# A change to a kernel

A Trainium2 kernel in raw Bass. Each change is traced through the code before it is run; then its result is given, and at the end why.

## The inputs

From the reference program:

~~~python
D_MODEL = 1024
BATCH = 1
SEQ = 512
DEPTH = 2
MLA_HEADS = 8
Q_LORA = 384
KV_LORA = 256
QK_NOPE = 64
QK_ROPE = 32
QK_HEAD = QK_NOPE + QK_ROPE
V_HEAD = 64
MLA_WIDTH = MLA_HEADS * V_HEAD
ROPE_BASE = 10000.0
Q_BLOCK = 128
POOL_WINDOWS = (2, 4, 8, 16)
POOL_GROUPS = len(POOL_WINDOWS)
POOL_WIDTH = 512
POOL_GC = POOL_WIDTH // POOL_GROUPS
N_BRANCHES = 2
IN_SPLITS = (Q_LORA, KV_LORA, QK_ROPE, POOL_WIDTH, N_BRANCHES * D_MODEL)
IN_WIDTH = sum(IN_SPLITS)
PEER_HEADS = 8
N_KEYS = 128
N_EXPERTS = N_KEYS * N_KEYS
PEER_KEY_DIM = 256
PEER_HALF = PEER_KEY_DIM // 2
PEER_TOPK = 16
PEER_CHUNK = 128
RMS_EPS = 1e-6
kernel_name = "hybrid_mla_pool_peer_encoder"
_drawn_inputs = setup_inputs
def setup_inputs(seed: int = 0) -> dict:
    key = jax.random.key(seed)
    ks = jax.random.split(key, 24)
    f32 = jnp.float32
    def nrm(k, shape, scale):
        return jax.random.normal(k, shape, f32) * scale
    def gain(k, shape):
        return 1.0 + 0.1 * jax.random.normal(k, shape, f32)
    L = DEPTH
    x = jax.random.normal(ks[0], (BATCH, SEQ, D_MODEL), f32)
    offsets = jax.random.randint(ks[1], (BATCH, 1), 0, 4096, dtype=jnp.int32)
    positions = jnp.arange(SEQ, dtype=jnp.int32)[None, :] + offsets
    return {
        "x": x,
        "positions": positions,
        "norm1_g": gain(ks[2], (L, D_MODEL)),
        "w_in": nrm(ks[3], (L, D_MODEL, IN_WIDTH), D_MODEL ** -0.5),
        "q_lora_g": gain(ks[4], (L, Q_LORA)),
        "kv_lora_g": gain(ks[5], (L, KV_LORA)),
        "w_uq": nrm(ks[6], (L, Q_LORA, MLA_HEADS * QK_HEAD), Q_LORA ** -0.5),
        "w_ukv": nrm(ks[7], (L, KV_LORA, MLA_HEADS * (QK_NOPE + V_HEAD)), KV_LORA ** -0.5),
        "q_head_g": gain(ks[8], (L, QK_HEAD)),
        "k_head_g": gain(ks[9], (L, QK_HEAD)),
        "w_o_mla": nrm(ks[10], (L, MLA_WIDTH, D_MODEL), MLA_WIDTH ** -0.5),
        "pool_w": nrm(ks[11], (L, POOL_GROUPS, POOL_GC, POOL_GC), POOL_GC ** -0.5),
        "pool_scale": gain(ks[12], (L, POOL_WIDTH)),
        "w_pool_out": nrm(ks[13], (L, POOL_WIDTH, D_MODEL), POOL_WIDTH ** -0.5),
        "gate_bias": nrm(ks[14], (L, N_BRANCHES, D_MODEL), 0.1),
        "w_out": nrm(ks[15], (L, D_MODEL, D_MODEL), D_MODEL ** -0.5),
        "norm2_g": gain(ks[16], (L, D_MODEL)),
        "peer_wq": nrm(ks[17], (L, D_MODEL, PEER_HEADS * PEER_KEY_DIM), D_MODEL ** -0.5),
        "peer_keys": nrm(ks[18], (L, PEER_HEADS, 2, N_KEYS, PEER_HALF), PEER_HALF ** -0.5),
        "peer_u": nrm(ks[19], (L, N_EXPERTS, D_MODEL), D_MODEL ** -0.5),
        "peer_v": nrm(ks[20], (L, N_EXPERTS, D_MODEL), PEER_HEADS ** -0.5),
    }
def setup_inputs(seed=0):
    import zlib
    import numpy as np
    out = dict(_drawn_inputs(seed))
    spreads = {}
    factors = {}
    for name, (base, spread) in spreads.items():
        noise = np.random.default_rng([zlib.crc32(name.encode()), seed]).standard_normal(out[name].shape)
        drawn = base * np.exp(spread * noise) if base else spread * noise
        out[name] = __import__('jax').numpy.asarray(drawn.astype(out[name].dtype))
    for name, factor in factors.items():
        out[name] = (out[name] * factor).astype(out[name].dtype)
    return out
~~~

## The kernel

This version passes the check below. Parts that the changes do not touch are left out, as marked.

~~~python
from contextlib import ExitStack
import numpy as np
import concourse.bass as bass
from concourse import mybir
ACT = mybir.ActivationFunctionType
ALU = mybir.AluOpType
AX = mybir.AxisListType.X
F32 = mybir.dt.float32
F32R = mybir.dt.float32r
U32 = mybir.dt.uint32
I32 = mybir.dt.int32
BF16 = mybir.dt.bfloat16
P = 128
LAYERS = 2
SEQ = 512
D = 1024
TT = SEQ // P
KD = D // P
HEADS, NOPE, ROPE, VH = 8, 64, 32, 64
QK = NOPE + ROPE
HALF = ROPE // 2
Q_LORA, KV_LORA = 384, 256
QT_, KVT = Q_LORA // P, KV_LORA // P
GROUPS = 4
PAD = 8
NK = 128
TOPK = 16
CANDS = TOPK + (TOPK - 1) * TOPK // 2
PH = 8
EPS = 1e-6
J_C, J_P, J_KPE, J_UQ, J_UKV, J_POOL, J_WPO = 0, 5, 9, 10, 13, 15, 16
J_GATE, J_WO, J_WOUT, J_WQ, J_U = 20, 36, 40, 48, 64
JOBS = J_U + NK
FILLED = 64
FIRST = 30
V_N1, V_N2, V_QG, V_KVG, V_PS, V_GB, V_QH, V_KH, V_ALL = 0, 8, 16, 19, 21, 25, 41, 42, 43
TB = 64
NTB = SEQ // TB
PER = dict(
    vectors_loaded=16, keys_loaded=16, block_loaded0=16 * JOBS // 2, block_loaded1=16 * JOBS // 2,
    high_part=JOBS, low_part=JOBS, block_used=JOBS, squares_summed=2, variance_inverted=2, rms_ready=2,
    rows_normed=4, norm_transposed=2 * KD, norm_high=2 * KD, norm_low=2 * KD, taken_by_act=40,
    taken_by_dve=10, latent_squared=5, latent_summed=1, latent_variance=1, latent_rms=1, kpe_taken=1, kpe_transposed=1, window_means=1,
    pool_high=4, pool_low=4, qkv_product=8, qkv_taken=8, heads_variance=1, heads_rms=1, head_sliced=8,
    head_transposed=8, head_high=8, head_low=8, gate_applied=16, head_scores=32, head_max=32, head_exp=32, probs_transposed=32,
    probs_taken=32, head_output=8, head_stored=8, attn_transposed=4, attn_high=4, attn_low=4, mix_full=8,
    mix_high=8, key_scores=16, key_scores_taken=16, best_shifted=1, best_exp=1, choice_ready=1,
    choice_transposed=3, onehots_ready=64, routed=128, routing_taken=128, routing_stored0=64,
# ... lines 49 to 53 left out
STARTS = dict(low_part=2, block_used=4, residual_added=7, weighted=4, v_low=2, head_stored=1, key_scores=2,
              key_scores_taken=2, routing_stored0=1, routing_stored1=1, output_product=9, gelu_done=2,
              routed=3, routing_taken=2, gate_applied=2)
def program(nc, x, pos, inv_freq, ident, edge, vecs, stream, peer_keys, peer_u, peer_v, out):
    route = nc.dram_tensor("route_dram", [NTB, P, NK, TB], F32, kind="Internal").ap()
    gelus = nc.dram_tensor("gelu_dram", [FILLED, P, SEQ], F32, kind="Internal").ap()
    ctx = ExitStack()
    with ctx:
        def sb(name, shape, dt=F32):
            return ctx.enter_context(nc.sbuf_tensor(name, shape, dt))
        X = sb("X", [P, TT, D])
        XH = sb("XH", [P, KD, SEQ], F32R)
        XL = sb("XL", [P, KD, SEQ], F32R)
        RAW = sb("RAW", [P, 2, 1024])
        RH = sb("RH", [P, 4, 1024], F32R)
        RL = sb("RL", [P, 4, 1024], F32R)
        IDN = sb("IDN", [P, P])
        IOTA = sb("IOTA", [P, P])
        IOTA4 = sb("IOTA4", [P, P, 4], BF16)
        ONES = sb("ONES", [P, 1])
        ROOT = sb("ROOT", [P, 1])
        EDGE = sb("EDGE", [P, GROUPS, 2, PAD])
        VEC = sb("VEC", [P, V_ALL])
        COS = sb("COS", [P, TT, HALF])
        SIN = sb("SIN", [P, TT, HALF])
        NRM = sb("NRM", [P, 3, TT])
        CN = sb("CN", [P, 3, 8])
        HGB = sb("HGB", [P, 2 * KD])
        GQS = sb("GQS", [P, 1])
        size = 116 * 1024
        sb("arena", [P, size // 4])
        start = nc.sbuf_base - size
        def at(name, offset, shape, dt=F32):
            n = 4
            for s in shape[1:]:
                n *= s
            assert offset + n <= size, name
            return nc.alloc_sbuf_tensor_at(name, shape, dt, offset=start + offset)
        K = 1024
        CH = at("CH", 0, [P, 5, SEQ], F32R)
        CL = at("CL", 10 * K, [P, 5, SEQ], F32R)
        SQT = at("SQT", 0, [P, TT * HEADS, QK])
        ROT = at("ROT", 12 * K, [P, 4, TT * HEADS * HALF])
        PR = at("PR", 0, [P, TT, SEQ])
        PT = at("PT", 8 * K, [P, TT, SEQ])
        XS = at("XS", 20 * K, [P, TT, D])
        MIXH = at("MIXH", 20 * K, [P, GROUPS, SEQ], F32R)
        MIXL = at("MIXL", 28 * K, [P, GROUPS, SEQ], F32R)
        O = at("O", 20 * K, [P, TT, SEQ])
        QH = at("QH", 28 * K, [P, SEQ], F32R)
        KH = at("KH", 30 * K, [P, SEQ], F32R)
        QL = at("QL", 16 * K, [P, SEQ], F32R)
        KL = at("KL", 18 * K, [P, SEQ], F32R)
        GATE = at("GATE", 36 * K, [P, 2, SEQ])
        QSL = at("QSL", 32 * K, [P, TT, QK])
        KSL = at("KSL", 32 * K + 1536, [P, TT, QK])
        SMALL = at("SMALL", 35 * K, [P, 256])
        RQ = SMALL[:, 0:32].rearrange("p (t h) -> p t h", t=TT)
        RK = SMALL[:, 32:64].rearrange("p (t h) -> p t h", t=TT)
        NMX = SMALL[:, 64:68]
        RSM = SMALL[:, 68:72]
        RIN = SMALL[:, 72:76]
        KPS = SMALL[:, 76:80]
        ROTC = at("ROTC", 52 * K, [P, 4, TT, HALF])
        PADDED = at("PADDED", 36 * K, [P, GROUPS, SEQ + 2 * PAD])
        WA = at("WA", 36 * K + 8448, [P, SEQ + 2 * PAD])
        WB = at("WB", 36 * K + 10560, [P, SEQ + 2 * PAD])
        KV = at("KV", 52 * K, [P, TT, D])
        YH = at("YH", 36 * K, [P, GROUPS, SEQ], F32R)
        YL = at("YL", 44 * K, [P, GROUPS, SEQ], F32R)
        OH = at("OH", 52 * K, [P, GROUPS, SEQ], F32R)
        OL = at("OL", 60 * K, [P, GROUPS, SEQ], F32R)
        SQC = at("SQC", 68 * K, [P, 5, SEQ])
        GAB = at("GAB", 68 * K, [P, 2 * KD, SEQ])
        Q = at("Q", 100 * K, [P, TT, HEADS, QK])
        T2 = at("T2", 100 * K, [P, 2, SEQ])
        KPE = at("KPE", 112 * K, [P, TT, ROPE])
        KPT = at("KPT", 114 * K, [P, SEQ])
        KEYS = at("KEYS", 0, [P, 2 * PH * NK])
        QF = at("QF", 8 * K, [P, 2, SEQ])
        SW = at("SW", 12 * K, [P, TT, NK])
        CAND = at("CAND", 14 * K, [P, TT, CANDS])
        CW = at("CW", 18 * K, [P, TT, CANDS])
        EQ = at("EQ", 22 * K, [P, TT, TOPK, TOPK])
# ... lines 138 to 143 left out
        JHL = at("JHL", 32 * K, [P, 2, TT, TOPK], U32)
        JF = at("JF", 32 * K + 512, [P, 2, TT, TOPK])
        J8 = at("J8", 42 * K, [P, TT, TOPK])
        BV = at("BV", 33 * K, [P, TT, P])
        GW = at("GW", 35 * K, [P, TT, P])
        BS = at("BS", 37 * K, [P, 2, TT * PH])
        I1 = at("I1", 38 * K, [P, TT, P])
        I2 = at("I2", 40 * K, [P, TT, P])
        STAGE = [at(f"STAGE{s}", 32 * K * s, [P, NK, TB]) for s in range(2)]
        IT = at("IT", 64 * K, [P, 5, SEQ], BF16)
        REST = at("REST", 69 * K, [P, 2, SEQ])
        OA = at("OA", 73 * K, [P, 2, 2, P, 4], BF16)
        OE = at("OE", 77 * K, [P, 2, P, 4], BF16)
        OB = at("OB", 88 * K, [P, 2, 3, 2, P, 4], BF16)
        VRAW = at("VRAW", 0, [P, 2, D])
        VHI = at("VHI", 8 * K, [P, 4, D], F32R)
        VLO = at("VLO", 24 * K, [P, 4, D], F32R)
        GC = at("GC", 40 * K, [P, 2, NTB, 2, TB])
        GEL = at("GEL", 48 * K, [P, 2, SEQ])
        GS = at("GS", 80 * K, [P, 4, SEQ])
        GB = at("GB", 88 * K, [P, 2, 2, SEQ])
        WF = at("WF", 52 * K, [P, 2, SEQ])
        WHI = at("WHI", 56 * K, [P, 4, SEQ], F32R)
        WLO = at("WLO", 64 * K, [P, 4, SEQ], F32R)
        PS = ctx.enter_context(nc.psum_tensor("PS", [P, 8, 512], F32))
        sems = {n: ctx.enter_context(nc.semaphore(n)) for n in PER}
        passed = ctx.enter_context(nc.semaphore("passed"))
        mix_low = ctx.enter_context(nc.semaphore("mix_low"))
        const_in = ctx.enter_context(nc.semaphore("const_in"))
        iota_made = ctx.enter_context(nc.semaphore("iota_made"))
        trig_arg = ctx.enter_context(nc.semaphore("trig_arg"))
        trig_made = ctx.enter_context(nc.semaphore("trig_made"))
        stored = ctx.enter_context(nc.semaphore("stored"))
        S = type("Sems", (), sems)
        def count(layer, name, n):
            return layer * PER[name] + n + STARTS.get(name, 0)
        def apart(engine):
            engine.sem_inc(passed, 1)
        block = ctx.enter_context(nc.Block())
        @block.sync
        def _(sp):
# ... lines 185 to 189 left out
            with sp.Fori(0, LAYERS) as l:
                def load_block(src, slot):
                    sp.dma_start(RAW[:, slot, :], src).then_inc(sems[f"block_loaded{slot}"], 16)
# ... lines 193 to 198 left out
                def load_query(n, q, slot):
                    sp.wait_ge(S.low_part, count(l, "low_part", n - 1))
                    load_block(stream[l, J_WQ + q], slot)
                def load_experts(n, c, slot):
                    sp.wait_ge(S.low_part, count(l, "low_part", n - 1))
                    load_block(peer_u[l, c], slot)
                def store_gelu(f, slot):
                    sp.wait_ge(S.gelu_done, count(l, "gelu_done", f + 1))
                    sp.dma_start(gelus[f], GS[:, slot, :]).then_inc(sems[f"gelu_stored{slot}"], 16)
# ... lines 208 to 216 left out
                def query_and_experts(i, k):
                    n = 44 + 12 * i + 3 * k
                    load_query(n, 4 * i + k, 3 * k % 2)
                    for m in range(2):
                        f = 8 * i + 2 * k + m - 4
                        load_experts(n + 1 + m, f, (3 * k + 1 + m) % 2)
                        store_gelu(f - 4, (2 * k + m) % 4)
# ... lines 224 to 233 left out
                def store_routing(b, s):
                    sp.wait_ge(S.routing_taken, count(l, "routing_taken", 16 * b + 16))
                    sp.dma_start(route[b], STAGE[s][:]).then_inc(sems[f"routing_stored{s}"], 16)
# ... lines 237 to 260 left out
                for s in range(4):
                    sp.wait_ge(sems[f"gelu_stored{s}"], count(l, f"gelu_stored{s}", 256))
                    apart(sp)
                def position(it, q, last=False):
                    pair, new = q // 2, q // 2 % 2
# ... lines 266 to 291 left out
        def _(pe):
            pe.wait_ge(iota_made, 1)
            pe.wait_ge(const_in, 80)
            with pe.Fori(0, LAYERS) as l:
                def passes(acc, sh, sl, mh, ml, first, last):
                    pe.matmul(acc, sh, mh, start=first, stop=False)
                    pe.matmul(acc, sh, ml, start=False, stop=False)
                    return pe.matmul(acc, sl, mh, start=False, stop=last)
                def by_columns(bank, slot, ks=range(KD), norm=None):
                    for k in ks:
                        if norm is not None:
                            pe.wait_ge(S.norm_low, count(l, "norm_low", KD * norm + k + 1))
                        w = slice(k * P, (k + 1) * P)
                        m = passes(PS[:, bank, :], RH[:, slot, w], RL[:, slot, w], XH[:, k, :], XL[:, k, :],
                                   k == 0, k == KD - 1)
                    return m
                def transpose_norm(n):
                    pe.wait_ge(S.rows_normed, count(l, "rows_normed", 2 * n + 2))
                    for k in range(KD):
                        if k >= 4:
                            pe.wait_ge(S.norm_low, count(l, "norm_low", KD * n + k - 3))
                        for t in range(TT):
                            m = pe.transpose(PS[:, k % 4, t * P:(t + 1) * P], XS[:, t, k * P:(k + 1) * P], IDN[:])
                        m.then_inc(S.norm_transposed, 1)
                transpose_norm(0)
                for j in range(J_C, J_P):
                    if j >= 2:
                        pe.wait_ge(S.taken_by_dve, count(l, "taken_by_dve", j - 1))
                    pe.wait_ge(S.low_part, count(l, "low_part", j + 1))
                    by_columns(4 if j == 0 else 2 * (j % 2), j % 4, norm=0 if j == 0 else None).then_inc(S.block_used, 1)
                for j in range(J_P, J_KPE):
                    pe.wait_ge(S.taken_by_dve, count(l, "taken_by_dve", min(j - 1, 5)))
                    if j >= 7:
                        pe.wait_ge(S.taken_by_act, count(l, "taken_by_act", j - 6))
                    pe.wait_ge(S.low_part, count(l, "low_part", j + 1))
                    by_columns(2 * (j % 2), j % 4).then_inc(S.block_used, 1)
                pe.wait_ge(S.low_part, count(l, "low_part", J_KPE + 1))
                for k in range(KD):
                    s, w = J_KPE % 4, slice(k * ROPE, (k + 1) * ROPE)
                    m = passes(PS[0:ROPE, 4, :], RH[:, s, w], RL[:, s, w], XH[:, k, :], XL[:, k, :], k == 0, k == KD - 1)
                m.then_inc(S.block_used, 1)
                pe.wait_ge(S.latent_squared, count(l, "latent_squared", 5))
                for t in range(TT):
# ... lines 335 to 339 left out
                pe.wait_ge(S.kpe_taken, count(l, "kpe_taken", 1))
                apart(pe)
                for t in range(TT):
                    m = pe.transpose(PS[:, 5, t * ROPE:(t + 1) * ROPE], KPT[0:ROPE, t * P:(t + 1) * P], IDN[0:ROPE, 0:ROPE])
                m.then_inc(S.kpe_transposed, 1)
                pe.wait_ge(S.taken_by_act, count(l, "taken_by_act", 4))
                for k in range(QT_):
# ... lines 347 to 359 left out
                    if k < QT_ - 1:
                        m.then_inc(S.block_used, 1)
                pe.wait_ge(S.qkv_product, count(l, "qkv_product", 4))
                pe.sem_inc(S.block_used, 1)
                pe.wait_ge(S.low_part, count(l, "low_part", J_UKV + 2))
                for t in range(TT):
# ... lines 366 to 373 left out
                pe.wait_ge(S.qkv_product, count(l, "qkv_product", 8))
                pe.sem_inc(S.block_used, KVT)
                pe.wait_ge(S.qkv_taken, count(l, "qkv_taken", 6))
                pe.wait_ge(S.window_means, count(l, "window_means", 1))
                pe.wait_ge(S.low_part, count(l, "low_part", J_POOL + 1))
                for g in range(GROUPS):
                    w = slice(g * P, (g + 1) * P)
                    m = passes(PS[:, g, :], RH[:, J_POOL % 4, w], RL[:, J_POOL % 4, w],
                               MIXH[:, g, :], MIXL[:, g, :], True, True)
                m.then_inc(S.block_used, 1)
                pe.wait_ge(S.pool_low, count(l, "pool_low", 4))
                pe.wait_ge(S.qkv_taken, count(l, "qkv_taken", 8))
                def two_tiles(j, mh, ml, bank):
                    for h in range(2):
                        for k in range(4):
                            w = slice((h * 4 + k) * P, (h * 4 + k + 1) * P)
                            m = passes(PS[:, bank + 2 * (j % 2) + h, :], RH[:, j % 4, w], RL[:, j % 4, w],
                                       mh[:, k, :], ml[:, k, :], k == 0, k == 3)
                    m.then_inc(S.block_used, 1)
                for j in range(J_WPO, J_GATE):
                    if j >= J_WPO + 2:
                        pe.wait_ge(S.taken_by_act, count(l, "taken_by_act", 4 + j - J_WPO - 1))
                    pe.wait_ge(S.low_part, count(l, "low_part", j + 1))
                    two_tiles(j, YH, YL, 4)
                pe.wait_ge(S.taken_by_act, count(l, "taken_by_act", 8))
                apart(pe)
                with pe.Fori(0, HEADS // 2) as pair:
                    for a in range(2):
                        h = 2 * pair + a
                        gate = J_GATE + 4 * pair + 2 * a
                        pe.wait_ge(S.head_sliced, count(l, "head_sliced", h + 1))
                        pe.wait_ge(S.head_stored, count(l, "head_stored", h))
                        for t in range(TT):
                            pe.transpose(PS[0:QK, 0, t * P:(t + 1) * P], QSL[:, t, :], IDN[:])
                        pe.wait_ge(S.taken_by_act, count(l, "taken_by_act", 8 + 2 * h))
                        for t in range(TT):
                            m = pe.transpose(PS[0:QK, 1, t * P:(t + 1) * P], KSL[:, t, :], IDN[:])
                        m.then_inc(S.head_transposed, 1)
                        pe.wait_ge(S.low_part, count(l, "low_part", gate + 1))
                        by_columns(6, 2 * a).then_inc(S.block_used, 1)
                        pe.wait_ge(S.head_high, count(l, "head_high", h + 1))
                        pe.wait_ge(S.head_low, count(l, "head_low", h + 1))
                        for t in range(TT):
                            tok = slice(t * P, (t + 1) * P)
                            passes(PS[:, 2 + t, :], QH[0:QK, tok], QL[0:QK, tok], KH[0:QK, :], KL[0:QK, :],
                                   True, True).then_inc(S.head_scores, 1)
                        pe.wait_ge(S.low_part, count(l, "low_part", gate + 2))
                        by_columns(1, 2 * a + 1, range(0, 4))
                        for t in range(TT):
                            by_columns(1, 2 * a + 1, range(4 + t, 5 + t))
                            pe.wait_ge(S.head_exp, count(l, "head_exp", 4 * h + t + 1))
                            if t == 1:
                                pe.wait_ge(S.taken_by_act, count(l, "taken_by_act", 8 + 2 * h + 1))
                            if t >= 2:
                                pe.wait_ge(S.probs_taken, count(l, "probs_taken", 4 * h + t - 1))
                            for k in range(TT):
                                m = pe.transpose(PS[:, 7 - t % 2, k * P:(k + 1) * P], PR[:, t, k * P:(k + 1) * P], IDN[:])
                            m.then_inc(S.probs_transposed, 1)
                        pe.wait_ge(S.probs_transposed, count(l, "probs_transposed", 4 * h + 4))
                        pe.sem_inc(S.block_used, 1)
                        pe.wait_ge(S.probs_taken, count(l, "probs_taken", 4 * h + 4))
                        for t in range(TT):
                            for k in range(TT):
                                m = pe.matmul(PS[:, 0, t * VH:(t + 1) * VH], PT[:, k, t * P:(t + 1) * P],
                                              KV[:, k, bass.ds(h * P + NOPE, VH)], start=k == 0, stop=k == TT - 1)
                        m.then_inc(S.head_output, 1)
                pe.wait_ge(S.head_stored, count(l, "head_stored", HEADS))
                for w in range(4):
                    for t in range(TT):
                        m = pe.transpose(PS[:, 4 + w, t * P:(t + 1) * P], O[:, t, w * P:(w + 1) * P], IDN[:])
                    m.then_inc(S.attn_transposed, 1)
                pe.wait_ge(S.attn_low, count(l, "attn_low", 4))
                pe.wait_ge(S.taken_by_act, count(l, "taken_by_act", 24))
                for j in range(J_WO, J_WOUT):
                    if j >= J_WO + 2:
                        pe.wait_ge(S.taken_by_dve, count(l, "taken_by_dve", 7 + j - J_WO - 2))
                    pe.wait_ge(S.low_part, count(l, "low_part", j + 1))
                    two_tiles(j, OH, OL, 0)
                for j in range(J_WOUT, J_WQ):
                    h, kk = divmod(j - J_WOUT, 4)
                    if h == 0:
                        pe.wait_ge(S.mix_high, count(l, "mix_high", 2 * kk + 2))
                        pe.wait_ge(mix_low, l * 8 + 2 * kk + 2)
                    if h == 1 and kk == 0:
# ... lines 458 to 466 left out
                    if kk < 3:
                        m.then_inc(S.block_used, 1)
                    else:
                        pe.wait_ge(S.projected, count(l, "projected", 4 * h + 4))
                        pe.sem_inc(S.block_used, 1)
                pe.wait_ge(S.residual_added, count(l, "residual_added", 8))
                transpose_norm(1)
                pe.wait_ge(S.keys_loaded, count(l, "keys_loaded", 16))
                def fill(f, n, slot, bank, ks=range(KD)):
                    if ks[0] == 0:
                        pe.wait_ge(S.gelu_done, count(l, "gelu_done", f - 1))
                        pe.wait_ge(S.low_part, count(l, "low_part", n + 1))
                    m = by_columns(bank, slot, ks)
                    if ks[-1] == KD - 1:
                        m.then_inc(S.block_used, 1)
                def query(n, k, block, slot, fills, norm=None):
                    pe.wait_ge(S.low_part, count(l, "low_part", block + 1))
                    by_columns(2 * (k % 2) if norm is None else 6, slot, norm=norm).then_inc(S.block_used, 1)
                    for a in fills[:1]:
                        fill(*a)
# ... lines 487 to 498 left out
                def query_and_experts(i, k):
                    n = 44 + 12 * i + 3 * k
                    query(4 * i + k, k, n, 3 * k % 4,
                          [(8 * i + 2 * k + m - 4, n + 1 + m, (3 * k + 1 + m) % 4, 6 + m) for m in range(2)])
# ... lines 503 to 532 left out
                def hidden(it, m):
                    c = FILLED + 4 * it + m
                    pe.wait_ge(S.gelu_done, count(l, "gelu_done", c - 3))
                    pe.wait_ge(S.low_part, count(l, "low_part", J_U + c + 1))
                    by_columns(m, m).then_inc(S.block_used, 1)
                def output(it, pair):
                    g = 4 * it + pair
                    pe.wait_ge(S.weighted_low, count(l, "weighted_low", 2 * g + 2))
                    pe.wait_ge(S.v_low, count(l, "v_low", 2 * g + 2))
                    for o in range(8):
                        t, h = divmod(o, 2)
                        pe.wait_ge(S.residual_added, count(l, "residual_added", 8 + 8 * g + o - 3))
                        for i in range(2):
                            s, tok, w = 2 * (pair % 2) + i, slice(t * P, (t + 1) * P), slice(h * 512, (h + 1) * 512)
                            m = passes(PS[:, 4 + o % 4, :], WHI[:, s, tok], WLO[:, s, tok],
                                       VHI[:, s, w], VLO[:, s, w], i == 0, i == 1)
                        m.then_inc(S.output_product, 1)
# ... lines 550 to 552 left out
                pe.wait_ge(S.gelu_done, count(l, "gelu_done", FILLED))
                apart(pe)
                with pe.Fori(0, 15) as it:
                    for half in range(2):
                        output(it, 2 * half)
                        output(it, 2 * half + 1)
                        hidden(it + 1, 2 * half)
                        hidden(it + 1, 2 * half + 1)
                for pair in range(4):
                    output(15, pair)
        @block.scalar
        def _(act):
            act.wait_ge(const_in, 80)
            act.wait_ge(trig_arg, 1)
            act.activation(SIN[:], ROTC[:, 0], ACT.Sin)
            act.activation(COS[:], ROTC[:, 1], ACT.Sin).then_inc(trig_made, 1)
            with act.Fori(0, LAYERS) as l:
                def hi(i, j):
                    n = 4 * i + j
                    act.wait_ge(sems[f"block_loaded{j % 2}"], 16 * (l * (JOBS // 2) + 2 * i + j // 2 + 1))
                    act.wait_ge(S.block_used, count(l, "block_used", n - 3))
                    act.activation(RH[:, j % 4, :], RAW[:, j % 2, :], ACT.Copy).then_inc(S.high_part, 1)
                def norm(n):
                    act.activation(ROOT[:], ONES[:], ACT.Sqrt)
                    for t in range(TT):
                        act.wait_ge(S.residual_added, count(l, "residual_added", 2 * t - 6 if n == 0 else t + 5))
                        m = act.activation(XS[:, t, :], X[:, t, :], ACT.Square, accum_out=NRM[:, 0, t:t + 1])
                    m.then_inc(S.squares_summed, 1)
                    act.wait_ge(S.variance_inverted, count(l, "variance_inverted", n + 1))
                    act.activation(NRM[:, 2, :], NRM[:, 1, :], ACT.Sqrt).then_inc(S.rms_ready, 1)
                    act.wait_ge(S.rms_ready, count(l, "rms_ready", n + 1))
                    act.activation(XS[:, TT - 1, :], X[:, TT - 1, :], ACT.Copy,
                                   scale=NRM[:, 2, TT - 1:TT]).then_inc(S.rows_normed, 1)
                def split_norm(n, gain):
                    for k in range(KD):
                        act.wait_ge(S.norm_transposed, count(l, "norm_transposed", KD * n + k + 1))
                        act.activation(XH[:, k, :], PS[:, k % 4, :], ACT.Copy,
                                       scale=VEC[:, gain + k:gain + k + 1]).then_inc(S.norm_high, 1)
                act.wait_ge(S.vectors_loaded, count(l, "vectors_loaded", 16))
                norm(0)
                hi(0, 0)
                hi(0, 1)
                split_norm(0, V_N1)
                for j in range(J_C, J_P):
                    hi(0, j + 2)
                    act.wait_ge(S.block_used, count(l, "block_used", j + 1))
                    bank = 4 if j == 0 else 2 * (j % 2)
                    act.activation(CH[:, j, :], PS[:, bank, :], ACT.Copy,
                                   scale=VEC[:, V_QG + j:V_QG + j + 1])
                    act.activation(SQC[:, j, :], PS[:, bank, :], ACT.Square).then_inc(S.latent_squared, 1)
                for j in range(J_P, J_KPE):
                    hi(0, j + 2)
                    act.wait_ge(S.block_used, count(l, "block_used", j + 1))
                    act.activation(PADDED[:, j - J_P, PAD:PAD + SEQ], PS[:, 2 * (j % 2), :],
                                   ACT.Copy).then_inc(S.taken_by_act, 1)
                for j in (11, 12, 13):
                    hi(0, j)
                act.wait_ge(S.block_used, count(l, "block_used", J_KPE + 1))
                act.activation(KPT[0:ROPE, :], PS[0:ROPE, 4, :], ACT.Copy).then_inc(S.kpe_taken, 1)
                act.wait_ge(S.latent_variance, count(l, "latent_variance", 1))
# ... lines 613 to 627 left out
                hi(0, J_POOL + 2)
                act.wait_ge(S.block_used, count(l, "block_used", J_POOL + 1))
                for g in range(GROUPS):
                    act.activation(YH[:, g, :], PS[:, g, :], ACT.Copy,
                                   scale=VEC[:, V_PS + g:V_PS + g + 1]).then_inc(S.pool_high, 1)
                for j in range(J_WPO, J_GATE):
                    hi(0, j + 2)
                    act.wait_ge(S.block_used, count(l, "block_used", j + 1))
                    n = KD + 2 * (j - J_WPO)
                    act.activation(GAB[:, n:n + 2, :], PS[:, 4 + 2 * (j % 2):6 + 2 * (j % 2), :],
# ... lines 638 to 640 left out
                with act.Fori(0, HEADS // 2) as pair:
                    for a in range(2):
                        h = 2 * pair + a
                        def gate(m):
                            hi(pair, J_GATE + 2 * a + m + 2)
                            act.wait_ge(S.block_used, count(l, "block_used", J_GATE + 2 * h + m + 1))
                            act.wait_ge(S.gate_applied, count(l, "gate_applied", 2 * h + m - 1))
                            act.activation(GATE[:, m, :], PS[:, 6 - 5 * m, :], ACT.Tanh, scale=0.5,
                                           bias=HGB[:, bass.ds(2 * h + m, 1)]).then_inc(S.taken_by_act, 1)
# ... lines 650 to 654 left out
                        for t in range(TT):
                            act.wait_ge(S.head_max, count(l, "head_max", 4 * h + t + 1))
                            act.activation(PR[:, t, :], PS[:, 2 + t, :], ACT.Exp, bias=NMX[:, t:t + 1],
                                           accum_out=RSM[:, t:t + 1]).then_inc(S.head_exp, 1)
                        gate(1)
                for w in range(4):
# ... lines 661 to 668 left out
                for j in range(J_WOUT, J_WQ):
                    hi(0, j + 2)
                norm(1)
                split_norm(1, V_N2)
                def take_query(n, k, block, bank):
                    act.wait_ge(S.block_used, count(l, "block_used", block + 1))
                    act.wait_ge(S.key_scores, count(l, "key_scores", n - 1))
                    act.activation(QF[:, k % 2, :], PS[:, bank, :], ACT.Copy).then_inc(S.taken_by_act, 1)
                def fill_gelu(f, n, turn, slot):
                    act.wait_ge(S.block_used, count(l, "block_used", n + 1))
                    if not isinstance(f, int) or f >= 4:
                        act.wait_ge(sems[f"gelu_stored{slot}"], count(l, f"gelu_stored{slot}", 16 * turn))
                    act.activation(GS[:, slot, :], PS[:, 6 + slot % 2, :], ACT.Gelu_apprx_tanh).then_inc(S.gelu_done, 1)
# ... lines 682 to 690 left out
                def query_and_experts(i, k):
                    j = 44 + 3 * k
                    hi(3 * i, j + 2)
                    take_query(4 * i + k, k, 12 * i + j, 2 * (k % 2))
                    for m in range(2):
                        hi(3 * i, j + 3 + m)
                        fill_gelu(8 * i + 2 * k + m - 4, 12 * i + j + 1 + m, 2 * i - 1 + (2 * k + m) // 4, (2 * k + m) % 4)
# ... lines 698 to 727 left out
                def position(it, q, last=False):
# ... lines 729 to 732 left out
                    if new:
                        act.wait_ge(S.block_used, count(l, "block_used", J_U + FILLED + 4 * it + m + 1))
                        act.wait_ge(S.weighted, count(l, "weighted", n - 3))
                        act.activation(GEL[:, q % 2, :], PS[:, m, :], ACT.Gelu_apprx_tanh).then_inc(S.gelu_done, 1)
# ... lines 737 to 748 left out
        def _(dve):
# ... lines 750 to 753 left out
            POSF, ANG, TURN = WA[:, 0:TT], ROTC[:, 2], ROTC[:, 3]
# ... lines 755 to 776 left out
            dve.tensor_tensor(ROTC[:, 1], ROTC[:, 1], TURN, ALU.add)
            dve.drain()
            dve.tensor_scalar(ROTC[:, 1], ROTC[:, 1], top, -top, ALU.min, ALU.max).then_inc(trig_arg, 1)
            dve.wait_ge(trig_made, 1)
            dve.drain()
            with dve.Fori(0, LAYERS) as l:
                def norm(n):
                    dve.wait_ge(S.squares_summed, count(l, "squares_summed", n + 1))
                    dve.tensor_scalar(NRM[:, 0, :], NRM[:, 0, :], 1.0 / D, EPS, ALU.mult, ALU.add)
                    dve.drain()
                    dve.reciprocal(NRM[:, 1, :], NRM[:, 0, :]).then_inc(S.variance_inverted, 1)
                    dve.wait_ge(S.rms_ready, count(l, "rms_ready", n + 1))
                    for t in range(TT - 1):
                        m = dve.tensor_scalar(XS[:, t, :], X[:, t, :], NRM[:, 2, t:t + 1], None, ALU.mult)
                    m.then_inc(S.rows_normed, 1)
                def split_norm(n, gain):
                    for k in range(KD):
                        dve.wait_ge(S.norm_high, count(l, "norm_high", KD * n + k + 1))
                        dve.scalar_tensor_tensor(XL[:, k, :], PS[:, k % 4, :], VEC[:, gain + k:gain + k + 1],
                                                 XH[:, k, :].bitcast(F32), ALU.mult, ALU.subtract).then_inc(S.norm_low, 1)
                dve.wait_ge(S.vectors_loaded, count(l, "vectors_loaded", 16))
                dve.tensor_scalar(GQS[:], VEC[:, V_QH:V_QH + 1], QK ** -0.5, None, ALU.mult)
                norm(0)
                dve.tensor_scalar(HGB[:], VEC[:, V_GB:V_GB + 2 * KD], 0.5, None, ALU.mult)
                split_norm(0, V_N1)
                for g in range(GROUPS):
                    dve.memset(PADDED[:, g, 0:PAD], 0.0)
                    m = dve.memset(PADDED[:, g, PAD + SEQ:], 0.0)
                dve.drain()
                for j in range(J_C, J_P):
                    dve.wait_ge(S.latent_squared, count(l, "latent_squared", j + 1))
                    dve.scalar_tensor_tensor(CL[:, j, :], PS[:, 4 if j == 0 else 2 * (j % 2), :], VEC[:, V_QG + j:V_QG + j + 1],
                                             CH[:, j, :].bitcast(F32), ALU.mult, ALU.subtract).then_inc(S.taken_by_dve, 1)
                dve.wait_ge(S.latent_summed, count(l, "latent_summed", 1))
                dve.tensor_scalar(CN[:, 0, 0:4], PS[:, 7, 0:4], 1.0 / Q_LORA, EPS, ALU.mult, ALU.add)
                dve.tensor_scalar(CN[:, 0, 4:8], PS[:, 7, 4:8], 1.0 / KV_LORA, EPS, ALU.mult, ALU.add)
                dve.drain()
                dve.reciprocal(CN[:, 1, :], CN[:, 0, :]).then_inc(S.latent_variance, 1)
                dve.wait_ge(S.kpe_transposed, count(l, "kpe_transposed", 1))
                dve.tensor_copy(KPE[:].rearrange("p t e -> p (t e)"), PS[:, 5, 0:TT * ROPE]).then_inc(S.taken_by_dve, 1)
                dve.wait_ge(S.taken_by_act, count(l, "taken_by_act", 4))
                for g in range(GROUPS):
                    src = PADDED[:, g, :]
# ... lines 820 to 852 left out
                def rotate(x1, x2, cos, sin, r):
                    dve.tensor_tensor(r[0], x1, cos, ALU.mult)
                    dve.tensor_tensor(r[1], x2, sin, ALU.mult)
                    dve.tensor_tensor(r[2], x1, sin, ALU.mult)
                    dve.tensor_tensor(r[3], x2, cos, ALU.mult)
                    dve.drain()
                    dve.tensor_tensor(x1, r[0], r[1], ALU.subtract)
                    dve.tensor_tensor(x2, r[2], r[3], ALU.add)
                    dve.drain()
# ... lines 862 to 883 left out
                dve.wait_ge(S.heads_rms, count(l, "heads_rms", 1))
                apart(dve)
                def slice_head(h):
                    def head_scale(r, n):
                        return r[:, :, bass.ds(h, 1)].to_broadcast([P, TT, n])
                    dve.tensor_tensor(QSL[:], Q[:, :, bass.ds(h, 1), :].rearrange("p t o e -> p (t o) e"),
                                      head_scale(RQ, QK), ALU.mult)
                    dve.tensor_tensor(KSL[:, :, 0:NOPE], KV[:, :, bass.ds(h * P, NOPE)], head_scale(RK, NOPE), ALU.mult)
                    dve.tensor_tensor(KSL[:, :, NOPE:QK], KPE[:], head_scale(RK, ROPE), ALU.mult).then_inc(S.head_sliced, 1)
                def head(h, last=False):
                    dve.wait_ge(S.head_high, count(l, "head_high", h + 1))
                    dve.scalar_tensor_tensor(QL[0:QK, :], PS[0:QK, 0, :], GQS[0:QK, :], QH[0:QK, :].bitcast(F32),
                                             ALU.mult, ALU.subtract)
                    dve.scalar_tensor_tensor(KL[0:QK, :], PS[0:QK, 1, :], VEC[0:QK, V_KH:V_KH + 1],
                                             KH[0:QK, :].bitcast(F32), ALU.mult, ALU.subtract).then_inc(S.head_low, 1)
                    if not last:
                        slice_head(h + 1)
                    for t in range(TT):
                        dve.wait_ge(S.head_scores, count(l, "head_scores", 4 * h + t + 1))
                        dve.tensor_reduce(NMX[:, t:t + 1], PS[:, 2 + t, :], AX, ALU.max, negate=True).then_inc(S.head_max, 1)
                    for t in range(TT):
                        dve.wait_ge(S.probs_transposed, count(l, "probs_transposed", 4 * h + t + 1))
                        dve.tensor_copy(PT[:, :, t * P:(t + 1) * P],
                                        PS[:, 7 - t % 2, :].rearrange("p (k q) -> p k q", k=TT)).then_inc(S.probs_taken, 1)
                    dve.wait_ge(S.head_exp, count(l, "head_exp", 4 * h + 4))
                    dve.reciprocal(RIN, RSM)
                    dve.drain()
                    dve.wait_ge(S.head_output, count(l, "head_output", h + 1))
                    dve.tensor_tensor(O[:, :, bass.ds(h * VH, VH)],
                                      PS[:, 0, 0:TT * VH].rearrange("p (t e) -> p t e", t=TT),
                                      RIN.unsqueeze(2).to_broadcast([P, TT, VH]), ALU.mult).then_inc(S.head_stored, 1)
                    dve.drain()
                slice_head(0)
                with dve.Fori(0, HEADS // 2 - 1) as pair:
                    head(2 * pair)
                    head(2 * pair + 1)
                head(HEADS - 2)
                head(HEADS - 1, last=True)
                for w in range(4):
                    dve.wait_ge(S.attn_high, count(l, "attn_high", w + 1))
                    dve.tensor_tensor(OL[:, w, :], PS[:, 4 + w, :], OH[:, w, :].bitcast(F32), ALU.subtract).then_inc(S.attn_low, 1)
                dve.wait_ge(S.gate_applied, count(l, "gate_applied", 2 * KD))
                for j in range(J_WO, J_WOUT):
                    dve.wait_ge(S.block_used, count(l, "block_used", j + 1))
                    for m in range(2):
                        n = 2 * (j - J_WO) + m
                        dve.tensor_tensor(T2[:, m, :], PS[:, 2 * (j % 2) + m, :], GAB[:, n, :], ALU.mult)
                        dve.drain()
                        dve.tensor_tensor(T2[:, m, :], T2[:, m, :], GAB[:, KD + n, :], ALU.add).then_inc(S.mix_full, 1)
                        dve.wait_ge(S.mix_high, count(l, "mix_high", n + 1))
# ... lines 934 to 936 left out
                for j in range(J_WOUT, J_WQ):
                    h, kk = divmod(j - J_WOUT, 4)
                    if kk == 3:
                        for t in range(TT):
                            w = slice(h * 512, (h + 1) * 512)
                            dve.wait_ge(S.projected, count(l, "projected", 4 * h + t + 1))
                            dve.tensor_tensor(X[:, t, w], PS[:, 4 - 4 * h + t, :], X[:, t, w], ALU.add).then_inc(S.residual_added, 1)
                norm(1)
                split_norm(1, V_N2)
                def best16(n, vals, idx, src, work):
# ... lines 947 to 959 left out
                with dve.Fori(0, 4) as i:
                    for head in range(2):
                        for half in range(2):
                            k = 2 * head + half
                            dve.wait_ge(S.key_scores, count(l, "key_scores", 4 * i + k + 1))
                            apart(dve)
                            best16(0, lambda t: V16[:, t, half, :], lambda t: I16[:, t, half, :],
                                   lambda t: PS[:, 4 + k % 2, t * P:(t + 1) * P], lambda t: SW[:, t, :])
# ... lines 968 to 1029 left out
                        def of_tokens(row):
                            return IT[:, row, bass.ds(8 * n, 8)].rearrange("p (g t) -> p g t", g=2).unsqueeze(
                                2).to_broadcast([P, 2, P, 4])
# ... lines 1033 to 1041 left out
                def add_outputs(g, first):
                    for o in range(first, first + 4):
                        t, h = divmod(o, 2)
                        w = slice(h * 512, (h + 1) * 512)
                        dve.wait_ge(S.output_product, count(l, "output_product", 8 * g + o + 1))
                        dve.tensor_tensor(X[:, t, w], PS[:, 4 + o % 4, :], X[:, t, w], ALU.add).then_inc(S.residual_added, 1)
# ... lines 1048 to 1077 left out
        def _(pool):
            for name, value in STARTS.items():
                pool.sem_inc(sems[name], value)
            pool.iota(IOTA[:], [[1, P]], base=0, channel_multiplier=0,
                      allow_small_or_imprecise_dtypes=True).then_inc(iota_made, 1)
            with pool.Fori(0, LAYERS) as l:
                def low(i, k):
                    pool.wait_ge(S.high_part, count(l, "high_part", 4 * i + k + 1))
                    pool.tensor_tensor(RL[:, k % 4, :], RAW[:, k % 2, :], RH[:, k % 4, :].bitcast(F32),
                                       ALU.subtract).then_inc(S.low_part, 1)
# ... lines 1088 to 1092 left out
                pool.wait_ge(S.latent_summed, count(l, "latent_summed", 1))
                apart(pool)
                pool.memset(GAB[:, 0:KD, :], 1.0)
                pool.drain()
                with pool.Fori(0, 4) as i:
                    for k in range(4):
# ... lines 1099 to 1101 left out
                        gab = GAB[:, bass.ds(n, 1), :].rearrange("p o t -> p (o t)")
                        apart(pool)
                        pool.tensor_scalar(GATE[:, k % 2, :], GATE[:, k % 2, :], 0.5, 0.5, ALU.mult, ALU.add)
                        pool.drain()
# ... lines 1106 to 1111 left out
def laid_out(x, positions, norm1_g, w_in, q_lora_g, kv_lora_g, w_uq, w_ukv, q_head_g, k_head_g,
# ... lines 1113 to 1115 left out
    L = LAYERS
# ... lines 1117 to 1132 left out
    for at, a in ((V_N1, norm1_g), (V_N2, norm2_g), (V_QG, q_lora_g), (V_KVG, kv_lora_g), (V_PS, pool_scale),
                  (V_GB, gate_bias.reshape(L, -1))):
# ... lines 1135 to 1145 left out
    return {
        "x": x,
        "pos": np.ascontiguousarray(positions.reshape(TT, P).T),
        "inv_freq": np.tile(inv, (P, 1)),
        "ident": np.eye(P, dtype=f),
        "edge": np.tile(edge.reshape(1, -1), (P, 1)),
# ... lines 1152 to 1157 left out
def kernel(**inputs):
    import concourse.bacc as bacc
    from concourse.bass_utils import run_bass_kernel_spmd
    arrays = laid_out(**{n: np.asarray(a) for n, a in inputs.items()})
    nc = bacc.Bacc("TRN2", target_bir_lowering=False, num_devices=1)
    aps = {n: nc.dram_tensor(f"in_{n}", a.shape, mybir.dt.from_np(a.dtype), kind="ExternalInput").ap()
           for n, a in arrays.items()}
    out = nc.dram_tensor("out", (1, SEQ, D), F32, kind="ExternalOutput").ap()
    program(nc, out=out, **aps)
    r = run_bass_kernel_spmd(nc, [{f"in_{n}": a for n, a in arrays.items()}], core_ids=[0])
    return r.results[0]["out"]
~~~

## The check

Each version is built for the chip and then run in the instruction-level simulator with its race detector on. The run must end, and the outputs must be finite and agree with the reference within bounds. A version can fail by a data race, a semaphore race, a deadlock, NaN or inf, wrong values, a read of memory that it has not written, or a refusal by the build. The simulator fills memory that was never written with NaN and refuses most reads of bytes that still belong to an earlier tile.

## Change 1, to the kernel above

~~~diff
--- before.py
+++ after.py
@@ -418,9 +418,9 @@
                             passes(PS[:, 2 + t, :], QH[0:QK, tok], QL[0:QK, tok], KH[0:QK, :], KL[0:QK, :],
                                    True, True).then_inc(S.head_scores, 1)
                         pe.wait_ge(S.low_part, count(l, "low_part", gate + 2))
-                        by_columns(1, 2 * a + 1, range(0, 4))
+                        by_columns(1, 2 * a + 1, range(0, 3))
                         for t in range(TT):
-                            by_columns(1, 2 * a + 1, range(4 + t, 5 + t))
+                            by_columns(1, 2 * a + 1, range(3 + t, 4 + t))
                             pe.wait_ge(S.head_exp, count(l, "head_exp", 4 * h + t + 1))
                             if t == 1:
                                 pe.wait_ge(S.taken_by_act, count(l, "taken_by_act", 8 + 2 * h + 1))
@@ -429,8 +429,7 @@
                             for k in range(TT):
                                 m = pe.transpose(PS[:, 7 - t % 2, k * P:(k + 1) * P], PR[:, t, k * P:(k + 1) * P], IDN[:])
                             m.then_inc(S.probs_transposed, 1)
-                        pe.wait_ge(S.probs_transposed, count(l, "probs_transposed", 4 * h + 4))
-                        pe.sem_inc(S.block_used, 1)
+                        by_columns(1, 2 * a + 1, range(7, 8)).then_inc(S.block_used, 1)
                         pe.wait_ge(S.probs_taken, count(l, "probs_taken", 4 * h + 4))
                         for t in range(TT):
                             for k in range(TT):
@@ -588,8 +587,8 @@
                         act.wait_ge(S.norm_transposed, count(l, "norm_transposed", KD * n + k + 1))
                         act.activation(XH[:, k, :], PS[:, k % 4, :], ACT.Copy,
                                        scale=VEC[:, gain + k:gain + k + 1]).then_inc(S.norm_high, 1)
+                norm(0)
                 act.wait_ge(S.vectors_loaded, count(l, "vectors_loaded", 16))
-                norm(0)
                 hi(0, 0)
                 hi(0, 1)
                 split_norm(0, V_N1)
@@ -794,9 +793,10 @@
                         dve.wait_ge(S.norm_high, count(l, "norm_high", KD * n + k + 1))
                         dve.scalar_tensor_tensor(XL[:, k, :], PS[:, k % 4, :], VEC[:, gain + k:gain + k + 1],
                                                  XH[:, k, :].bitcast(F32), ALU.mult, ALU.subtract).then_inc(S.norm_low, 1)
+                norm(0)
                 dve.wait_ge(S.vectors_loaded, count(l, "vectors_loaded", 16))
+                apart(dve)
                 dve.tensor_scalar(GQS[:], VEC[:, V_QH:V_QH + 1], QK ** -0.5, None, ALU.mult)
-                norm(0)
                 dve.tensor_scalar(HGB[:], VEC[:, V_GB:V_GB + 2 * KD], 0.5, None, ALU.mult)
                 split_norm(0, V_N1)
                 for g in range(GROUPS):
~~~

### Trace

1. Hunks in order.
   - PE head loop: bank 1's gate accumulation is resplit as k=0..2, then 3+t inside the `t` loop, then k=7 after it. The wait on `probs_transposed` and the `sem_inc` of `block_used` go; the k=7 matmul carries the increment.
   - act: `norm(0)` moves ahead of the `vectors_loaded` wait; it touches ROOT, X, XS, NRM, `residual_added`, `squares_summed`, `rms_ready`.
   - dve: `norm(0)` moves ahead of its `vectors_loaded` wait and of GQS; an `apart(dve)` is added.

2. Bank 1 sum. k runs 0,1,2; then t=0..3 gives 3,4,5,6; then 7. Each occurs once, with `start` only at k=0 and `stop` at k=7. The transposes between go to `PS[:, 7 - t % 2, ...]`, banks 7 and 6, and the Trainium skill limits a first-matmul clear to the output's own bank. The sum is complete.

3. Does bank 1 have other users meanwhile? K's transposes there are read by act and DVE before `pe.wait_ge(S.head_low, ... h + 1)`, which precedes k=0. `gate(1)` reads bank 1 after `block_used` reaches J_GATE+2h+2, an increment now carried by the k=7 matmul. The bank is clean.

4. Can `block_used` be met by mixed increments? For h=0 the gate-0 matmul increments, then the k=7 matmul, then h=1's `by_columns(6, 2 * a)`. All are PE matmuls, and they finish in program order, so no sequencer increment can overtake.

5. Did the removed self-wait guard PR, PT or banks 6 and 7? DVE waits `probs_transposed` 4h+t+1 before each PT copy, and PE waits `probs_taken` 4h+4 before the output matmul and the next head. Act rewrites PR only after `head_max` of h+1, issued by DVE after those waits. Could k=7 deadlock? It needs only the slot that `low_part` gate+2 already covered, and act reaches `gate(1)` after its four Exps, which do not need k=7. No cycle arises.

6. Act `norm(0)`, layer 0. It reads X, ONES and NRM, not VEC. `act.wait_ge(const_in, 80)` is five DMAs of 16, matching five constant inputs; `residual_added` starts at 7 and t=0..3 ask for 1,3,5,7. Nothing from VEC is needed until `split_norm`, after the wait. ONES' writer is not printed, but the order before it in layer 0 is otherwise unchanged.

7. Act `norm(0)`, layer 1. `residual_added` gains 8 + 64*8 = 520 a layer. For t=0 the wait is 520-6+7 = 521, that is 514 increments: the last group (g=63) has only o=0 and o=1 added. Act then writes `XS[:, 0, :]`, bytes 20K..24K of the arena. What else lives there? VHI starts at 8K with 4K slots, so slot 3 is 20K..24K, exactly the same bytes.

8. Who reads VHI slot 3 then? `output(15, 3)` uses `s = 2 * (pair % 2) + i`, slots 2 and 3, for all o=0..7. With 514 increments in, products o=2..7 need not be done; o=6 and 7 even wait on later `residual_added` values. So the Square on X tile 0 can overwrite VHI slot 3 while PE still has to read it. The waits printed inside `norm` do not order the pair.

9. The other tiles: t=1 and t=2 cover 24K..32K, VLO slots 0 and 1, last read by g=62, done by then. t=3 covers 32K..36K, VLO slot 2, read by g=63, but its wait is all 520. Only t=0 is exposed.

10. What kept the earlier order? Between act's layer-0 tail and `norm(0)` stood `act.wait_ge(S.vectors_loaded, ...)`. The SP lines that load VEC (193 to 198) and act's tail (737 to 748) are left out. If SP loads VEC only after the previous layer's last residual, the moved wait was the fence; a fence in act's tail would still hold. Printed act code shows no other.

11. DVE `norm(0)`. It waits `squares_summed`, which follows act's t=3 wait for all 520, and its XS writes follow `rms_ready`. PE's products are all consumed by then. GQS and HGB still follow `vectors_loaded`, and `apart(dve)` only increments `passed`. No fault is added.

12. Weighing. The PE change holds. The act move removes the one visible fence before XS tile 0 overlays VHI slot 3 in layer 1, while PE may still read that slot. The forecast is a data race reported there, with the reservation that an unseen wait in act's tail could still order the two.

Verdict before the run: it fails with a data race (chance of passing: 35 in 100).

### Result

The version read memory that it had not written, or went out of bounds.

~~~text
RuntimeError: Attempt to read data for sbuf tensor VHI_110 (id: 87) accessed memory that's potentially conflicting with
  - XS_55 (line 91, 
~~~

## Trying a fix

Steps 7 and 8 found this: `VHI_110` is VHI and `XS_55` is XS, whose tile 0 shares slot 3; the message is cut after "line 91,". Act's moved `norm(0)` set it off. Tile 0's Square must wait for all residual additions, which keeps `norm(0)` ahead of `vectors_loaded`.

~~~diff
--- before.py
+++ after.py
@@ -575,5 +575,5 @@
                     act.activation(ROOT[:], ONES[:], ACT.Sqrt)
                     for t in range(TT):
-                        act.wait_ge(S.residual_added, count(l, "residual_added", 2 * t - 6 if n == 0 else t + 5))
+                        act.wait_ge(S.residual_added, count(l, "residual_added", 0 if n == 0 else t + 5))
                         m = act.activation(XS[:, t, :], X[:, t, :], ACT.Square, accum_out=NRM[:, 0, t:t + 1])
                     m.then_inc(S.squares_summed, 1)
~~~

With 520 additions a layer, tile 0 in layer 1 now waits for 527 instead of 521. DVE reaches that only after every output product, so PE has finished with VHI. Layer 0 waits for the 7 supplied at the start, and t=3 already used both thresholds, so no deadlock is added. The remaining risk is another ordering that the old wait for the vectors supplied in left-out lines, or a hidden fault in the PE hunk; success is likely. Chance of passing: 86 in 100.

The patched version passed the check.

The run confirms that the patch closes the reported fault and that `norm(0)` can stay ahead of `vectors_loaded` in this check; the patched version was not run on a chip. It cures the overlay by order and gives up the overlap of the squares of tiles 0 to 2 with the last additions. "must wait for all residual additions" is too strong: a wait for the last output product would also protect VHI.

## Why change 1 failed

An overlay may be written only when the old tile's last reader has finished; that the rule applies here comes from the code's offsets, by which XS tile 0 and VHI slot 3 share their bytes. Before the change act's wait for the vectors stood in front of the Square and likely held it back; the load's issue is not printed. A chip could be harmed too: the Trainium skill's overview calls unsynchronised access to one memory a real hazard, so PE could multiply by squares (not run).

The trace in hindsight. Steps 7 to 10 reached the real pair, and their numbers recount correctly. The error is in step 12, "The forecast is a data race reported there". It assumed that the missing order would be reported as a race, without asking which check meets it first.

Step 8's own order, the Square first and later products afterwards, makes the next VHI read a read of another tile's data, which the check refuses and lists apart from a data race. The two names over the same bytes, both made by `alloc_sbuf_tensor_at`, showed that this check applied.

A smaller gap: step 6 says that the `const_in` wait is "five DMAs of 16, matching five constant inputs"; the loads are among the lines left out, so this is inferred from the 80 and the five inputs `x, pos, inv_freq, ident, edge`. It does not affect the finding.

To carry over. When a wait is moved below work that writes a scratch buffer, compare that buffer's byte range with every overlaid buffer that may still be read, also across the loop's back edge. If in the simulated run the write comes before a remaining read through the old name, this check can report the read of another tile's bytes rather than a race.
